# A change to a kernel

A Trainium2 kernel in raw Bass. Each change is traced through the code before it is run; then its result is given, and at the end why.

## The inputs

From the reference program:

~~~python
D_MODEL = 1024
BATCH = 1
SEQ = 512
DEPTH = 1
CHUNK = 64
N_MEM = 256
MIX_WIDTH = D_MODEL
M_WIDTH = MIX_WIDTH // 2
M_HEADS = 4
M_HDIM = M_WIDTH // M_HEADS
M_CONV = 4
F_BIAS_LO = 3.0
F_BIAS_HI = 6.0
R_WIDTH = MIX_WIDTH - M_WIDTH
R_HDIM = 64
R_HEADS = R_WIDTH // R_HDIM
R_DECAY_LORA = 64
R_AAA_LORA = 64
R_GATE_LORA = 160
DECAY_SCALE = math.exp(-0.5)
X_HEADS = 4
X_HDIM = D_MODEL // X_HEADS
D_FF = 2816
FFN_CONV = 3
NORM_EPS = 1e-6
GN_EPS = 64e-5
M_COLS = 4 * M_WIDTH + 2 * M_HEADS
R_COLS = 3 * R_WIDTH + R_DECAY_LORA + R_AAA_LORA + R_GATE_LORA
IN_COLS = M_COLS + R_COLS
MEM_LEN = 256
ROPE_THETA = 500000.0
EPS = 1e-6
NEG = -1e30
Q_BLOCK = 128
N_BRANCH = 3
BRANCH_WIDTH = 512
A_HEADS = 8
A_HEAD_DIM = 64
A_ROT = A_HEAD_DIM // 4
IDX_HEADS = 8
IDX_DIM = 64
IDX_ROT = IDX_DIM // 4
TOPK_MAX = 256
B_HEADS = 8
B_NOPE = 64
B_ROPE = 32
B_VDIM = 64
B_QK = B_NOPE + B_ROPE
B_Q_RANK = 384
B_KV_RANK = 256
M_HEAD_DIM = 128
_drawn_inputs = setup_inputs
def setup_inputs(seed=0):
    out = dict(first_inputs(seed))
    for name, value in second_inputs(seed + 1).items():
        if name != "x":
            out[name + "_2"] = value
    return out
def setup_inputs(seed=0):
    import zlib
    import numpy as np
    out = dict(_drawn_inputs(seed))
    spreads = {}
    factors = {'norm_mix': 2.811,
     'm_conv_b': 7.819,
     'm_norm_g': 6.73,
     'r_a0': 3.293,
     'r_kk': 8.0,
     'r_gn_g': 7.506,
     'r_gn_b': 6.72,
     'norm_x': 8.0,
     'norm_mem': 8.0,
     'norm_ffn': 3.866,
     'f_conv_b': 5.644,
     'norm_final': 2.756,
     'g_norm_2': 7.951,
     'g_qn_a_2': 8.0,
     'g_kn_a_2': 8.0,
     'g_cq_2': 8.0,
     'g_ckv_2': 8.0,
     'g_qn_b_2': 8.0,
     'g_kn_b_2': 8.0,
     'g_mem_2': 8.0,
     'g_qn_m_2': 8.0,
     'g_kn_m_2': 8.0}
    for name, (base, spread) in spreads.items():
        noise = np.random.default_rng([zlib.crc32(name.encode()), seed]).standard_normal(out[name].shape)
        drawn = base * np.exp(spread * noise) if base else spread * noise
        out[name] = __import__('jax').numpy.asarray(drawn.astype(out[name].dtype))
    for name, factor in factors.items():
        out[name] = (out[name] * factor).astype(out[name].dtype)
    return out
~~~

## The kernel

This version passes the check below. Parts that the changes do not touch are left out, as marked.

~~~python
import math
from collections import namedtuple
from contextlib import ExitStack, contextmanager
import numpy as np
import concourse.bass as bass
from concourse import mybir
F32 = mybir.dt.float32
F32R = mybir.dt.float32r
I32 = mybir.dt.int32
ALU = mybir.AluOpType
ACT = mybir.ActivationFunctionType
AX = mybir.AxisListType.X
P = 128
S = 512
# ... lines 15 to 45 left out
SLOT = 1024
SLOTS = 4
PARTS = 4
ROW = S * 4
LEAD = PARTS - 1
def feature_tile(mat, col, cols=P, rows=D, row=0):
    return [b for r in range(0, rows, P) for b in padded([(mat, row + r, min(P, rows - r), col, cols)])]
def padded(blocks, before=0):
# ... lines 54 to 145 left out
    for j in range(3):
        put(f"f_conv_w{j}", inputs["f_conv_w"][0, j])
    put("eps", np.full(P, EPS, np.float32))
    put("gn_eps", np.full(P, GN_EPS, np.float32))
    put("bias_i", inputs["m_gate_b"][0, :MH])
    put("bias_f", inputs["m_gate_b"][0, MH:], start=32)
    mu = inputs["r_mu"][0]
    put("mu_rkv", mu[:3 * RW])
    put("mu_wa", mu[3 * RW:3 * RW + 128])
    put("mu_g", mu[3 * RW + 128:])
    gain = inputs["g_qn_b_2"].reshape(-1)
    put("g_qn_b_turned", np.concatenate([gain[BNOPE + BROPE // 2:], gain[BNOPE:BNOPE + BROPE // 2]]), start=BQK)
    for n in ("g_qn_a_2", "g_kn_a_2"):
        put(n, np.concatenate([inputs[n][0], inputs[n][0]]))
    return np.stack(cols, 1)
def constant_table():
    at, parts, n = {}, [], 0
    def put(name, a):
        nonlocal n
        full = np.zeros((P, a.shape[1]), np.float32)
        full[:a.shape[0]] = a
        at[name] = (n, a.shape[1])
        parts.append(full)
        n += a.shape[1]
    i = np.arange(P)
    r, c = i[:, None], i[None, :]
    put("ident", np.eye(P))
    put("ones", np.ones((P, P)))
    put("ones_half", (r // 64 == c // 64) * 1.0)
    cols = np.arange(2 * MAX_ROWS)[None, :]
    put("ones_column", (cols == MAX_ROWS - 1) * np.ones((P, 1)))
    put("ones_halves", (cols == MAX_ROWS - 2 + r // 64) * 1.0)
    put("key_le_query", (r <= c) * 1.0)
    r64, c64 = r % CH, np.arange(CH)[None, :]
    put("before", (r64 < c64) * 1.0)
    put("upto", (r64 <= c64) * 1.0)
    put("eye", (r64 == c64) * 1.0)
    b = 1
    while b < CH:
        put(f"level{b}", ((r64 // (2 * b) == c64 // (2 * b)) & (r64 % (2 * b) < b) & (c64 % (2 * b) >= b)) * 1.0)
        b *= 2
    put("level1_lower", ((r64 // 2 == c64 // 2) & (r64 % 2 == 1) & (c64 % 2 == 0)) * 1.0)
    a_rot = np.zeros((P, P))
    for base in (0, 64):
        for j in range(AROT // 2):
            a_rot[base + j + 8, base + j] = -1.0
            a_rot[base + j, base + j + 8] = 1.0
    put("rotate_a", a_rot)
    b_rot = np.zeros((BQK, BQK))
    for j in range(BROPE // 2):
        b_rot[BNOPE + j + 16, BNOPE + j] = -1.0
        b_rot[BNOPE + j, BNOPE + j + 16] = 1.0
    put("rotate_b", b_rot)
    fa = THETA ** (-(np.arange(0, AROT, 2, dtype=np.float32) / np.float32(AROT)))
    fb = THETA ** (-(np.arange(0, BROPE, 2, dtype=np.float32) / np.float32(BROPE)))
    put("freq_a", np.where(i % 64 < AROT, fa[i % 8], 0.0)[:, None])
    put("freq_b", np.where(i >= BNOPE, fb[(i - BNOPE) % 16], 0.0)[:, None])
    put("turn_sign", np.where(i < BQK + BROPE // 2, -1.0, 1.0)[:, None])
    put("ones_rope", ((r >= BNOPE) & (r < BQK) & (np.arange(2 * BH)[None, :] >= BH)) * 1.0)
    put("causal", np.concatenate([np.zeros((P, S - P)), np.where(c <= r, 0.0, NEG)], 1))
    put("chunk_start", np.tile((np.arange(S) % CH != 0)[None, :], (P, 1)) * 1.0)
    return np.concatenate(parts, 1).astype(np.float32), at
class Counter:
    def __init__(self, sem):
        self.sem, self.base, self.total = sem, 0, 0
    def inc(self):
        self.total += 1
        return self.sem, 1
    def ge(self, n):
        return self.sem, self.base + n
    def all(self):
        return self.sem, self.base + self.total
class Kernel:
    def __init__(self, nc, ctx):
        self.nc, self.ctx, self.counters, self.names = nc, ctx, {}, 0
        self.holes = [(-(-nc.sbuf_base // 32) * 32, nc.sbuf_top // 32 * 32)]
        self.small, self.placed = 0, {}
    def counter(self, name):
        if name not in self.counters:
            self.counters[name] = Counter(self.ctx.enter_context(self.nc.semaphore(name)))
        return self.counters[name]
    @contextmanager
    def stage(self):
        with self.nc.Block() as block:
            yield block
        for s in self.counters.values():
            s.base += s.total
            s.total = 0
    def sbuf(self, ctx, name, shape, dt=F32, high=False, streamed=False):
        size = -(-math.prod(shape[1:]) * 4 // 32) * 32
        phase = self.placed["parts"] if streamed else 0
        step = ROW if streamed else 32
        def begin(hole):
            return hole[1] - size - (hole[1] - size - phase) % step if high else hole[0] + (phase - hole[0]) % step
        fits = [(i, hole) for i, hole in enumerate(self.holes) if hole[0] <= begin(hole) <= hole[1] - size]
        i, hole = fits[-1 if high else 0]
        start = begin(hole)
        self.holes[i:i + 1] = [rest for rest in ((hole[0], start), (start + size, hole[1])) if rest[0] < rest[1]]
        ctx.callback(self.release, start, start + size)
        self.placed[name] = start
        return self.nc.alloc_sbuf_tensor_at(name, shape, dt, offset=start)
    def over(self, name, shape, dt, other, offset=0):
        return self.nc.alloc_sbuf_tensor_at(name, shape, dt, offset=self.placed[other] + offset)
    def release(self, start, end):
        holes = []
        for hole in sorted(self.holes + [(start, end)]):
            if holes and holes[-1][1] == hole[0]:
                holes[-1] = (holes[-1][0], hole[1])
            else:
                holes.append(hole)
        self.holes = holes
    def fresh(self, name):
        self.names = self.names + 1
        return f"{name}_{self.names}"
    def const(self, name, rows=P):
        at, n = self.const_at[name]
        return self.consts[0:rows, at:at + n]
    def vec(self, name, tile=0, rows=P):
        c = VECTORS[name] + tile
        return self.vecs[0:rows, c:c + 1]
    def slot(self, t):
        return self.parts[:, t % PARTS, 0, :], self.parts[:, t % PARTS, 1, :]
    def prefetch(self, sp, used_at_end):
        if used_at_end > self.used_before:
            self.used_before, self.split_at_end = used_at_end, used_at_end + LEAD
        while self.loaded < min(len(self.plan), self.split_at_end + SLOTS):
            t = self.loaded
            if t >= SLOTS:
                sp.wait_ge(self.low_ready, t - SLOTS + 1)
            w = block_width(self.plan[t][1])
            sp.dma_start(self.ring[:, t % SLOTS, 0:w], self.weights[t, :, 0:w]).then_inc(self.landed[t % SLOTS], 16)
            self.loaded += 1
    def load_next(self, sp):
        t, w = self.loaded, block_width(self.plan[self.loaded][1])
        assert t < SLOTS
        sp.dma_start(self.ring[:, t, 0:w], self.weights[t, :, 0:w]).then_inc(self.landed[t], 16)
        self.loaded += 1
    def split_first(self, dve):
        w = block_width(self.plan[0][1])
        assert self.split_l == 0
        dve.wait_ge(self.high_ready, 1)
        self.nc.vector.tensor_tensor(self.parts[:, 0, 1, 0:w], self.ring[:, 0, 0:w], self.parts[:, 0, 0, 0:w].bitcast(F32),
                                     ALU.subtract).then_inc(self.low_ready, 1)
        self.split_l = 1
    def split_high(self, act, upto):
        while self.split_h < min(len(self.plan), upto):
            t, w = self.split_h, block_width(self.plan[self.split_h][1])
            act.wait_ge(self.landed[t % SLOTS], 16 * (t // SLOTS + 1))
            if t >= PARTS:
                act.wait_ge(self.tile_used, t - PARTS + 1)
            self.nc.scalar.copy(self.parts[:, t % PARTS, 0, 0:w], self.ring[:, t % SLOTS, 0:w]).then_inc(self.high_ready, 1)
            self.split_h += 1
    def split_low(self, pool, upto):
        while self.split_l < min(len(self.plan), upto):
            t, w = self.split_l, block_width(self.plan[self.split_l][1])
            pool.wait_ge(self.high_ready, t + 1)
            self.nc.gpsimd.tensor_tensor(self.parts[:, t % PARTS, 1, 0:w], self.ring[:, t % SLOTS, 0:w],
                                         self.parts[:, t % PARTS, 0, 0:w].bitcast(F32), ALU.subtract).then_inc(self.low_ready, 1)
            self.split_l += 1
    def prefetch_split(self, sp):
        self.split_at_end = max(self.split_at_end, self.split_l)
        self.prefetch(sp, self.used_before)
    def load_small(self, sp, dst, src):
        sp.dma_start(dst, src).then_inc(self.small_landed, 16)
        self.small += 16
    def small_load(self):
        return self.small_landed, self.small
    def tile_ready(self, t):
# ... lines 314 to 319 left out
def halves(k, ctx, name, shape, high=False):
    streamed = shape[-1] == S
    return Halves(k.sbuf(ctx, name + "_hi", shape, F32R, high, streamed), k.sbuf(ctx, name + "_lo", shape, F32R, high, streamed))
# ... lines 323 to 334 left out
    def emit(k, pe, t0, bank, arriving=None):
# ... lines 336 to 348 left out
    def __init__(self, name, emit, engine, take, tiles=1, then=None):
        self.name, self.emit, self.engine, self.take, self.tiles, self.then = name, emit, engine, take, tiles, then
# ... lines 351 to 501 left out
def project_tokens(k, name, x, tokens, take, ktiles=DT, width=512, before=None):
    nt = tokens // P
    first, per = k.used, SLOT // width
# ... lines 505 to 535 left out
    def __init__(self, k, ctx, groups, n=S, per=1, room=None, landed=None, tag="", names=(), kept=None, sum_bank=0, mean_bank=None, turn_bank=4, wides=None, turn_banks=None):
# ... lines 537 to 790 left out
def rms_norm(k, ctx, src, dst, gain, n=S, tiles=DT, room=None, landed=None, tag=""):
# ... lines 792 to 849 left out
    def __init__(self, name, x, bank, engine, take, n=S, ktiles=DT):
        self.name, self.x, self.engine, self.do_take, self.n, self.ktiles = name, x, engine, take, n, ktiles
        self.tiles, self.banks = -(-ktiles // 8), [bank]
# ... lines 853 to 860 left out
class TokenFill:
    def __init__(self, name, x, tokens, banks, dst, ktiles=DT, width=512):
        self.name, self.x, self.banks, self.dst, self.ktiles, self.width = name, x, banks, dst, ktiles, width
        self.engine, self.nt, self.per = "act", tokens // P, SLOT // width
# ... lines 865 to 928 left out
def mixer(k, x_ctx, y_ctx):
    nc = k.nc
    k.y = k.sbuf(y_ctx, "y", [P, DT, S])
    with ExitStack() as in_ctx:
# ... lines 933 to 941 left out
        with ExitStack() as m_ctx:
# ... lines 943 to 951 left out
            assert k.placed["m_e"] == k.placed["m_v"] + ST * MW * 4
# ... lines 953 to 991 left out
def mlstm(k, h_in, arriving, early, qk, v, o, rkv, wa, gd, lora, lora_g, pairs, rooms, core, raw, norm):
# ... lines 993 to 1014 left out
        bank = FILLS[i % 2]
# ... lines 1016 to 1140 left out
    with k.stage() as block:
# ... lines 1142 to 1226 left out
        def _(act):
# ... lines 1228 to 1235 left out
            k.split_high(act, PARTS + 1)
            arriving.act_roots(act)
            k.split_high(act, PARTS + 2)
# ... lines 1239 to 1303 left out
        def _(dve):
# ... lines 1305 to 1316 left out
            chain(nc.vector.tensor_scalar(k.keep_share[:], k.vecs[:, c:c + 15], -1.0, 1.0, ALU.mult, ALU.add))
# ... lines 1318 to 1369 left out
        def _(pool):
            arriving.pool_squares(pool)
            k.split_low(pool, PARTS + 2)
# ... lines 1373 to 1382 left out
def shifted(k, dve, chain, bank, dst, mu, tile, rows=P, at=0):
# ... lines 1384 to 1516 left out
def rwkv_core(k, pairs, lanes, step_T, gain, gd, lora_g, rkv, norm):
# ... lines 1518 to 1526 left out
    def pe_turn(pe, g, nth, parts):
        lane, own = groups[g][nth]
        C = lane.count
        for i in parts:
# ... lines 1531 to 1581 left out
        for bank, left, right in ((lane.new, lane.invT, lane.tmp), (lane.newT, lane.tmp, lane.invT)):
# ... lines 1583 to 1624 left out
    def act_turned(act, g, nth, parts):
        lane = lanes[nth]
        C = lane.count
        for i in parts:
# ... lines 1629 to 1716 left out
        bank = k.banks[gate_bank[p]]
# ... lines 1718 to 1818 left out
    bank = [b[:, 0:PAIRS * CH].rearrange("p (q v) -> p q v", q=PAIRS) for b in k.banks]
# ... lines 1820 to 2134 left out
        self.k, self.h, self.gain, self.root, self.squares, self.total, self.bank = k, h, gain, root, squares, total, bank
# ... lines 2136 to 2147 left out
        k.nc.scalar.activation(self.root, k.banks[self.bank], ACT.Sqrt, bias=k.vec("eps"), scale=1.0 / D).then_inc(*G("rooted").inc())
# ... lines 2149 to 2223 left out
def memory_attention(k, x_ctx, y_ctx):
    nc = k.nc
    with ExitStack() as ctx:
        h = halves(k, ctx, k.fresh("h"), [P, DT, S], high=True)
# ... lines 2228 to 2244 left out
def normed_memory(k, ctx, raw, gain, sum_bank=0, turn_bank=4):
# ... lines 2246 to 2264 left out
def add_and_glu(k, o, oh, h, act_t, gate, raw, root, start):
# ... lines 2266 to 2307 left out
    with k.stage() as block:
# ... lines 2309 to 2342 left out
        def _(dve):
# ... lines 2344 to 2350 left out
            nc.vector.tensor_tensor(start.gains[:], k.vecs[:, VECTORS["norm_final"]:VECTORS["norm_final"] + DT],
                                    k.vecs[:, VECTORS["g_norm_2"]:VECTORS["g_norm_2"] + DT], ALU.mult).then_inc(*G("gains_ready").inc())
# ... lines 2353 to 2394 left out
        def high(act, f):
# ... lines 2396 to 2398 left out
        def _(act):
# ... lines 2400 to 2407 left out
            for f in range(FT):
                k.split_high(act, first + 2 * f + 1 + LEAD)
                if f:
                    high(act, f - 1)
# ... lines 2412 to 2414 left out
            high(act, FT - 1)
# ... lines 2416 to 2458 left out
        self.count, self.before = count, before
# ... lines 2460 to 2471 left out
    def __init__(self, k, ctx, freq, cos, sin, room, raw=None, landed=None):
# ... lines 2473 to 2506 left out
        self.ctx, self.h_ctx, self.branch, self.at, self.index = (ExitStack() for _ in range(5))
# ... lines 2508 to 2548 left out
        for total, bank in zip(self.totals, banks):
# ... lines 2550 to 2553 left out
        k.nc.scalar.activation(self.root, k.banks[bank], ACT.Sqrt, bias=k.vec("eps"), scale=1.0 / D).then_inc(*G("rooted").inc())
# ... lines 2555 to 2775 left out
def close_branch(k, n, y, z, sg, merged, background, before=None):
# ... lines 2777 to 2789 left out
class Latent:
    def __init__(self, k):
        self.at, self.c_ctx, self.key_ctx = ExitStack(), ExitStack(), ExitStack()
        self.key = k.sbuf(self.at, "b_k", [P, BH, S], high=True)
        self.c = self.key[:, 0:5, :]
    def more(self, k):
        self.v = k.sbuf(self.at, "b_v", [P, ST, BH * BV], high=True)
        self.q_scale = k.sbuf(self.at, "b_q_scale", [P, ST, BH], high=True)[:]
# ... lines 2798 to 2825 left out
def close_sparse(k, y, z, sg, merged, background, latent):
# ... lines 2827 to 2868 left out
    with k.stage() as block:
# ... lines 2870 to 2925 left out
        def _(act):
# ... lines 2927 to 2938 left out
            def high(i):
# ... lines 2940 to 2956 left out
            for i in range(3):
                high(i)
            k.split_high(act, first + 7 + LEAD)
            for i in (3, 4):
                high(i)
# ... lines 2962 to 3069 left out
def sparse_branch(k, start, latent):
    nc = k.nc
    with start.branch as ctx:
        y, z = start.y, start.z
        sg = k.sbuf(ctx, "a_gate", [P, DT, S], high=True)
        with start.at as at_ctx:
            qk = k.x
            v = k.sbuf(at_ctx, "a_v", [P, ST, AH * AHD], high=True)
            chosen = k.sbuf(at_ctx, "a_chosen", [P, ST, S], high=True)
            q_scale = k.sbuf(at_ctx, "a_q_scale", [P, ST, AH], high=True)
# ... lines 3080 to 3159 left out
        close_branch(k, 1, y, z, sg, merged, background, before=lambda sp: k.load_small(sp, k.memory_rows, k.mem2T))
def close_memory(k, y, z, sg, merged, background):
    nc, G = k.nc, k.counter
    with ExitStack() as ctx:
# ... lines 3164 to 3170 left out
        with k.stage() as block:
# ... lines 3172 to 3179 left out
            def _(pe):
                for m in range(DT):
                    feature_major(yh, 4)(k, pe, first + m, k.banks[m])
                parts = [(m, 0, DT - 2) for m in range(3)] + [(m, DT - 2, DT) for m in range(3)] + [(m, 0, DT) for m in range(3, DT)]
                for m, begin, end in parts:
# ... lines 3185 to 3289 left out
                for t in range(4):
                    k.split_high(act, k_first + t + 1 + LEAD)
                    if t == 0:
                        q_norm.act_squares(act)
                    act.wait_ge(k.tile_used, k_first + t + 1)
                    nc.scalar.copy(key[:, t, :], k.banks[t][:, 0:MEM]).then_inc(*G("bank_taken_act").inc())
                q_norm.act_root(act)
                for j in range(VT):
                    k.split_high(act, v_first + j + 1 + LEAD)
                    if j == 0:
                        k_norm.act_squares(act)
                    if j == 1:
                        q_norm.act_wide(act, 0, 2)
                    if j == 2:
                        q_norm.act_wide(act, 2, 4)
                act.wait_ge(k.tile_used, v_first + VT)
                for t in range(MEM // P):
                    nc.scalar.copy(value[:, t, :], k.banks[4 + t])
                k_norm.act_root(act)
                background.act(act, 1)
                k_norm.act_wide(act, 0, 4)
                background.act(act, 11)
            @block.vector
            def _(dve):
                mem_norm.dve(dve)
                q_norm.dve_means(dve)
                q_norm.dve_rstd(dve)
                q_norm.dve_parts(dve, 0, 4)
                k_norm.dve_means(dve)
                k_norm.dve_rstd(dve)
                k_norm.dve_parts(dve, 0, 4)
            @block.gpsimd
            def _(pool):
                k.split_low(pool, q_first + LEAD)
                mem_norm.pool_squares(pool)
                k.split_low(pool, q_first + 3 + LEAD)
                mem_norm.pool_parts(pool)
                k.split_low(pool, k_first + 1 + LEAD)
                q_norm.pool_squares(pool)
                k.split_low(pool, v_first + 1 + LEAD)
                k_norm.pool_squares(pool)
                k.split_low(pool, k.split_h)
            @block.sync
            def _(sp):
                k.prefetch(sp, k_first)
                sp.wait_ge(*mem_norm.named("whole_ready").ge(DT))
                sp.dma_start(k.x[:], k.x_spill).then_inc(k.spilled, 16)
                k.prefetch_split(sp)
    return background
def memory_branch(k, merged):
    nc = k.nc
    with ExitStack() as ctx:
        y, z, sg = k.sbuf(ctx, "m2_y", [P, 4, S]), k.sbuf(ctx, "m2_z", [P, 4, S]), k.sbuf(ctx, "m2_gate", [P, DT, S])
        with ExitStack() as at_ctx:
            key = k.sbuf(at_ctx, "m2_k", [P, 4, MEM])
            value = k.sbuf(at_ctx, "m2_v", [P, MEM // P, 512])
            q = k.sbuf(at_ctx, "m2_q", [P, 4, S])
            with ExitStack() as mem_ctx:
                mem, mem_norm = normed_memory(k, mem_ctx, k.memory_rows, "g_mem_2", 6, 6)
                background = prepare_memory(k, q, key, value, mem, mem_norm, y, z, sg)
            units = []
            for h in range(4):
                for t in range(ST):
                    tok = slice(t * P, (t + 1) * P)
                    units.append(Unit([(q[:, h, tok], key[:, h, :])], MEM,
                                      [lambda c, h=h: value[:, c, h * P:(h + 1) * P]], P, y[:, h, :]))
            attend(k, units, P ** -0.5, background, 1)
        close_memory(k, y, z, sg, merged, background)
def second_block(k, start):
    nc = k.nc
    with start.ctx:
        with start.h_ctx:
            k.h = start.h
            latent = Latent(k)
            merged = sparse_branch(k, start, latent)
            latent_branch(k, merged, latent)
            memory_branch(k, merged)
def build(nc, weights, vectors, constants, xT, memT, mem2T, lora, positions, out, plan, const_at, n_vec):
    with ExitStack() as ctx:
        k = Kernel(nc, ctx)
        k.plan, k.weights, k.const_at, k.loaded, k.used, k.out = plan, weights, const_at, 0, 0, out
        k.ring = k.sbuf(ctx, "ring", [P, SLOTS, SLOT])
        k.consts = k.sbuf(ctx, "consts", [P, constants.shape[1]])
        k.vecs = k.sbuf(ctx, "vecs", [P, n_vec])
        k.x = k.sbuf(ctx, "x", [P, DT, S])
        k.parts = k.sbuf(ctx, "parts", [P, PARTS, 2, SLOT], F32R)
        psum = ctx.enter_context(nc.psum_tensor("banks", [P, 8, 512], F32))
        k.psum = psum
        k.banks = [psum[:, b, :] for b in range(8)]
        k.landed = [ctx.enter_context(nc.semaphore(f"slot{i}_landed")) for i in range(SLOTS)]
        k.high_ready = ctx.enter_context(nc.semaphore("high_ready"))
        k.low_ready = ctx.enter_context(nc.semaphore("low_ready"))
        k.spilled = ctx.enter_context(nc.semaphore("spilled"))
        k.x_spill = nc.dram_tensor("x_spill", (P, DT, S), F32, kind="Internal").ap()
        k.xT, k.split_h, k.split_l, k.used_before, k.split_at_end = xT, 0, 0, 0, 0
        k.tile_used = ctx.enter_context(nc.semaphore("tile_used"))
        x_landed = [ctx.enter_context(nc.semaphore(f"x_half{i}_landed")) for i in range(2)]
        tables_landed = ctx.enter_context(nc.semaphore("tables_landed"))
        k.background_taken, k.taken_in_background = ctx.enter_context(nc.semaphore("background_taken")), 0
        k.small_landed = ctx.enter_context(nc.semaphore("small_landed"))
        k.stored = ctx.enter_context(nc.semaphore("out_stored"))
        k.lora, k.memT, k.mem2T, k.positions = lora, memT, mem2T, positions
        def load_inputs(sp):
            for half, sem in enumerate(x_landed):
                part = slice(half * DT // 2, (half + 1) * DT // 2)
                sp.dma_start(k.x[:, part, :], xT[:, part, :]).then_inc(sem, 16)
                if half == 0:
                    sp.dma_start(k.consts[:, 0:2 * P], constants[:, 0:2 * P]).then_inc(tables_landed, 16)
                    sp.dma_start(k.vecs[:], vectors).then_inc(tables_landed, 16)
                    k.load_next(sp)
        def load_tables(sp):
            sp.dma_start(k.consts[:, 2 * P:], constants[:, 2 * P:]).then_inc(tables_landed, 16)
        k.x_spilled = [(sem, 32) for sem in x_landed]
        k.load_inputs, k.load_tables, k.tables_landed = load_inputs, load_tables, (tables_landed, 48)
        k.inputs_landed = lambda i: (tables_landed, 32) if i is None else (x_landed[i * 2 // DT], 16)
        stages(k)
def stages(k):
    with ExitStack() as x_ctx, ExitStack() as y_ctx:
        mixer(k, x_ctx, y_ctx)
        start = memory_attention(k, x_ctx, y_ctx)
    second_block(k, start)
def kernel(**inputs):
    import concourse.bacc as _bacc
    from concourse.bass_utils import run_bass_kernel_spmd as _run
    plan = weight_plan()
    weights = np.zeros((len(plan), P, SLOT), np.float32)
    mats = {n: np.asarray(inputs[n][0]) for n in ("w_in", "w_out", "x_wq", "x_wkv", "x_wo", "f_up", "f_down",
                                      "w_in_2", "w_uq_2", "w_ukv_2", "w_mem_kv_2", "w_branch_2", "w_out_2")}
    mats["w_branch_2"] = mats["w_branch_2"].reshape(-1, D)
    for t, (_, blocks) in enumerate(plan):
        at = 0
        for mat, row, rows, col, cols in blocks:
            if mat:
                weights[t, :rows, at:at + cols] = mats[mat][row:row + rows, col:col + cols]
            at += cols
    def tiles(a):
        return np.ascontiguousarray(np.asarray(a).T.reshape(DT, P, -1).transpose(1, 0, 2))
    lora = np.zeros((P, 3, RW), np.float32)
    lora[:64, 0], lora[64:, 0] = inputs["r_w_up"][0], inputs["r_a_up"][0]
    lora[:, 1], lora[:LORA_G - P, 2] = inputs["r_g_up"][0, :P], inputs["r_g_up"][0, P:]
    vectors = vector_table(inputs)
    constants, const_at = constant_table()
    arrays = {
        "weights": weights, "vectors": vectors, "constants": constants, "xT": tiles(inputs["x"][0]),
        "memT": tiles(inputs["mem"][0]), "mem2T": tiles(inputs["mem_2"][0]), "lora": lora,
        "positions": np.ascontiguousarray(inputs["positions_2"]),
    }
    nc = _bacc.Bacc("TRN2", target_bir_lowering=False, num_devices=1)
    args = [nc.dram_tensor(n, a.shape, mybir.dt.from_np(a.dtype), kind="ExternalInput").ap() for n, a in arrays.items()]
    out = nc.dram_tensor("outT", (P, DT, S), F32, kind="ExternalOutput").ap()
    build(nc, *args, out, plan, const_at, vectors.shape[1])
    r = _run(nc, [arrays], core_ids=[0])
    got = np.asarray(r.results[0]["outT"])
    return np.ascontiguousarray(got.transpose(1, 0, 2).reshape(D, S).T)[None]
~~~

## The check

Each version is built for the chip and then run in the instruction-level simulator with its race detector on. The run must end, and the outputs must be finite and agree with the reference within bounds. A version can fail by a data race, a semaphore race, a deadlock, NaN or inf, wrong values, a read of memory that it has not written, or a refusal by the build. The simulator fills memory that was never written with NaN and refuses most reads of bytes that still belong to an earlier tile. The race detector takes semaphore waits and drains, with what follows from them, as order. Queue order serves between TensorE's matmuls and transposes, except in the row-tile case below; on another engine it does not order a compute instruction's write after an earlier compute instruction's read, whatever the distance. It also counts as data races, when nothing orders them, two engines on one PSUM bank and 32-partition quadrant, reads included; two matmuls from different row tiles of one tiling mode into one bank and quadrant; and two Pool instructions in which different Q7 cores both read or both write the same 16 partitions, the cores being counted from each operand's start partition. A wait on an engine's compute instruction covers its earlier compute instructions. Most reads of SBUF or PSUM bytes last written under another tensor's name are refused, padding included.

## Change 1, to the kernel above

~~~diff
--- before.py
+++ after.py
@@ -226,8 +226,7 @@
         return self.counters[name]
     @contextmanager
     def stage(self):
-        with self.nc.Block() as block:
-            yield block
+        yield self.block
         for s in self.counters.values():
             s.base += s.total
             s.total = 0
@@ -3402,7 +3401,9 @@
         k.x_spilled = [(sem, 32) for sem in x_landed]
         k.load_inputs, k.load_tables, k.tables_landed = load_inputs, load_tables, (tables_landed, 48)
         k.inputs_landed = lambda i: (tables_landed, 32) if i is None else (x_landed[i * 2 // DT], 16)
-        stages(k)
+        with nc.Block() as block:
+            k.block = block
+            stages(k)
 def stages(k):
     with ExitStack() as x_ctx, ExitStack() as y_ctx:
         mixer(k, x_ctx, y_ctx)
~~~

### Trace

1. The diff, in order.
- Hunk 1: `stage()` no longer opens `with self.nc.Block() as block:`. It yields `self.block`, then runs `s.base += s.total` and `s.total = 0`. No operand, bank or shape changes.
- Hunk 2: one `with nc.Block() as block:` surrounds `stages(k)` and `k.block = block` stores it. Every `with k.stage() as block:` now receives the same object.

2. Does `self.block` exist at its first use? `k.block = block` is set before `stages(k)`, and every stage lies under `stages`. The name is sound.

3. Does the semaphore arithmetic break? Take a counter with 8 increments in stage A: `base` goes 0 to 8 and `total` returns to 0. In stage B `ge(1)` asks for 9. The values were already cumulative over the kernel, since `Counter` never clears anything. `low_ready`, `high_ready` and `tile_used` count absolute tile numbers: tile 0 waits `landed[0] >= 16`, tile 4 waits 32, tile 8 waits 48. These targets remain the same.

4. Can the removal make a deadlock? Each engine keeps its program order if bodies are emitted as they are decorated, and a barrier only adds waits. Dropping it leaves every increment in place, so no new cycle follows from the printed lines. How the builder treats a second `@block.tensor` body in one block is not shown.

5. What did the block's end provide? The stage closures hold only local waits, and the old code placed an end of block between any two stages. If that end joins the engines, the join is gone between stages. The Trainium skill's big-picture page says each engine has its own stream and runs in parallel, synchronised only through semaphores. With no drain in the printed code, cross-stage orders between engines must now come from a counter.

6. Weight ring, first, middle and last tile. `prefetch` for t=4 waits `low_ready >= 1`, `split_high` for t=4 waits `tile_used >= 1`, and `split_low` waits `high_ready >= t+1`. The last tile follows the same formula. The ring and `parts` are protected across stages without the barrier.

7. Value handed from `prepare_memory` to `attend`. The writer is `nc.scalar.copy(value[:, t, :], k.banks[4 + t])`, t=0 and 1, without a `then_inc`. Later ACT work (`k_norm.act_root`, `act_wide`) could carry a signal covering it, but a reader in the next stage must wait on that. The printed units merely name `value[:, c, ...]`; attend's waits are left out.

8. Key and query. The last writer on DVE is `k_norm.dve_parts(dve, 0, 4)`, the last statement of the vector body, while the next stage's scores read `(q[:, h, tok], key[:, h, :])` on TensorE. Within the old stage nobody printed waits for this final DVE work: the PE body ahead of it ends with its own matmuls. With an end of block it was complete; now TensorE can arrive at the scores while DVE is still scaling key.

9. PSUM between stages. `close_memory` begins its PE body with `feature_major(yh, 4)(k, pe, first + m, k.banks[m])` for m=0..7, so all eight banks are written. `arriving` is left at None and no printed wait precedes it. Banks 0 to 7 served the stages before, whose final evacuations run on ACT. A `tile_used` or `low_ready` count tells of weight tiles and need not cover the last of those evacuations. The PSUM page states that a TensorE write against a ScalarE or VectorE read of one bank and quadrant collides, even at different addresses. This pair is left unordered by the printed lines.

10. SBUF reuse. `ctx.callback(self.release, start, start + size)` returns the range to `holes` when Python leaves the context, and a later `sbuf` hands out the same bytes at once. `m2_k`, `m2_v` and `m2_q` are released after `attend`, and `close_memory` allocates next under other names. `release` adds no wait. Writes there can overlap attend's last TensorE reads unless a wait left out of the print covers them. The same question recurs at every stage with a released context.

11. DMA counts. `small_landed` uses a running total with absolute waits. A load issued in a later stage can now be in flight with an earlier one, so 16 partial increments may mix; the DMA page warns of this. A semaphore race is possible, depending on hidden loads.

12. Weighing. Arithmetic, names and ring survive. Stage handovers of banks lose their order, and those of key/query and reused bytes may. The semaphore mix and a builder refusal of repeated bodies are possible but rest on unseen lines. The forecast is that unordered accesses to the same memory will be reported first.

Verdict before the run: it fails with a data race (chance of passing: 4 in 100).

### Result

The version failed with a data race.

~~~text
PsumBankConflict: PSUM bank conflict (core 0): PE WRITE(banks) and the earlier DVE READ(banks) both use PSUM bank 3, partitions 0-31, and nothing orders them: the earlier instruction is DVE instruction #350 and engine PE is only synchronized with DVE instructions through #348.
Prior Instruction I-4334 : DVE TensorTensor out=[dt.float32@rkv_56_set+3136:[[6144, 128], [128, 4], [1, 64]]] in=[dt.float32@banks_set+1536:[[4096, 128], [1, 256]], dt.float32@rkv_56_set+3136:[[6144, 128], [128, 4], [1, 64]]] op=AluOpType.add  update:S[query_added0]++1
Current Instruction I-4549 :  PE Matmult out=[dt.float32@banks_set+1536:[[4096, 128], [1, 128]]] in=[dt.float32@consts_50_set:[[2483, 128], [1, 128]], dt.float32@x_52_set:[[4096, 128], [1, 128]]] start_tensor_calc=True stop_tensor_calc=True is_transpose=True tile_size=(128, 128) tile_position=(0, 0) 
~~~

## Why change 1 failed

Another version passed the same check. Against the failing version:

~~~diff
--- before.py
+++ after.py
@@ -226,7 +226,8 @@
         return self.counters[name]
     @contextmanager
     def stage(self):
-        yield self.block
+        with self.nc.Block() as block:
+            yield block
         for s in self.counters.values():
             s.base += s.total
             s.total = 0
@@ -3369,9 +3370,10 @@
         k.plan, k.weights, k.const_at, k.loaded, k.used, k.out = plan, weights, const_at, 0, 0, out
         k.ring = k.sbuf(ctx, "ring", [P, SLOTS, SLOT])
         k.consts = k.sbuf(ctx, "consts", [P, constants.shape[1]])
-        k.vecs = k.sbuf(ctx, "vecs", [P, n_vec])
+        k.placed["parts"] = 0
+        k.parts = k.sbuf(ctx, "parts", [P, PARTS, 2, SLOT], F32R, streamed=True)
         k.x = k.sbuf(ctx, "x", [P, DT, S])
-        k.parts = k.sbuf(ctx, "parts", [P, PARTS, 2, SLOT], F32R)
+        k.vecs = k.sbuf(ctx, "vecs", [P, n_vec], high=True)
         psum = ctx.enter_context(nc.psum_tensor("banks", [P, 8, 512], F32))
         k.psum = psum
         k.banks = [psum[:, b, :] for b in range(8)]
@@ -3401,9 +3403,7 @@
         k.x_spilled = [(sem, 32) for sem in x_landed]
         k.load_inputs, k.load_tables, k.tables_landed = load_inputs, load_tables, (tables_landed, 48)
         k.inputs_landed = lambda i: (tables_landed, 32) if i is None else (x_landed[i * 2 // DT], 16)
-        with nc.Block() as block:
-            k.block = block
-            stages(k)
+        stages(k)
 def stages(k):
     with ExitStack() as x_ctx, ExitStack() as y_ctx:
         mixer(k, x_ctx, y_ctx)
~~~

The change made `stage()` yield one shared `self.block`, so the end of a block no longer stands between two stages. The reported pair shows what that end did. DVE instruction #350, a TensorTensor add, reads `banks` at offset 1536, which is 3 × 512: bank 3. It updates `query_added0`. The PE transpose I-4549 writes the same offset from `consts` and `x`. PE is synchronised with DVE only through #348, two instructions short, so neither a wait nor a join covers the read. The message does not name stages, but the kernel before the change passed and differs only in where blocks begin and end, so an end of block stood between this read and this write.

The deciding rule is in the message and the check: two engines on one PSUM bank and quadrant need an order, reads included. The repair's first hunk brings back `with self.nc.Block() as block:` per stage, and its third drops the outer block. Its second hunk only moves allocations in SBUF, `vecs` and `parts` among them, and orders nothing on PSUM. That restores a real order and is a cure. In the passing kernel the same block protected these lines.

A chip would be exposed too: the PSUM page says the hardware does not arbitrate, raises `PSUM_COLLISION`, and that colliding reads mostly return wrong data. Whether the two meet in time there was not run.

The trace in hindsight. The forecast was right. Step 5 decided it, and step 9 found the right class: a TensorE write to a bank that another engine still reads. Its example, `close_memory` after `attend`, is not the reported pair, which reads into `rkv_56` and transposes from `x_52`.

Step 5 is false in "The stage closures hold only local waits": the printed bodies also wait on the kernel-wide `tile_used`, `high_ready`, `low_ready` and `landed`, as steps 3 and 6 themselves show. Step 8 is unsupported in "the PE body ahead of it ends with its own matmuls", since that PE body is left out. Step 11 is right that `small_load` gives a running total, but "A load issued in a later stage can now be in flight with an earlier one" is unsupported as something new: whether each stage waits for its loads is not printed.

Steps 7 to 11 rested on left-out lines. The result settles that the build accepts repeated bodies in one block; the pairs of steps 7 to 10 stay open. The passing version has the per-stage block that answers them.

To carry over. When per-stage blocks are merged into one, take each PSUM bank's last reader before the old boundary and first writer after it, and require semaphore waits or drains that cover that reader; counters for weight tiles did not cover the DVE read here.
